# A change to a kernel

A Trainium2 kernel in raw Bass. Each change is traced through the code before it is run; then its result is given, and at the end why.

## The inputs

From the reference program:

~~~python
D_MODEL = 1024
BATCH = 1
SEQ = 512
DEPTH = 1
CHUNK = 64
N_HEADS_A = 4
HEAD_DIM_A = 64
WIDTH_A = N_HEADS_A * 2 * HEAD_DIM_A
Q_BLOCK = 128
N_HEADS_B = 8
HEAD_DIM_B = 64
WIDTH_B = N_HEADS_B * HEAD_DIM_B
N_PREV_CHUNKS = 8
REL_CLIP = 128
IN_COLS = 3 * WIDTH_A + 3 * WIDTH_B + 2 * D_MODEL
N_EXPERTS = 32
TOP_K = 4
D_FF = 1024
SWIGLU_ALPHA = 1.702
SWIGLU_LIMIT = 7.0
EXPERT_BLOCK = 128
DEEPNORM_ALPHA = (2 * DEPTH) ** 0.25
DEEPNORM_BETA = (8 * DEPTH) ** -0.25
LN_EPS = 1e-5
HEAD_DIM = D_MODEL // 16
NSA_HEADS = 6
NSA_KV_GROUPS = 2
NSA_HPG = NSA_HEADS // NSA_KV_GROUPS
CMP_BLOCK = 32
CMP_STRIDE = 16
CMP_HIDDEN = 2 * HEAD_DIM
SLC_BLOCK = 64
SLC_TOPN = 16
WINDOW = 512
NSA_QBLOCK = 64
FORCE_BONUS = 1000.0
NEG_BIG = -1e30
LB_FLOOR = 1e-30
SB_HEADS = 4
SB_QBLOCK = 128
HG_HEADS = 6
HG_KDIM = HEAD_DIM
HG_VDIM = HEAD_DIM
HG_CHUNK = 64
NUM_BUCKETS = 32
MAX_DISTANCE = 128
D_NSA = NSA_HEADS * HEAD_DIM
D_KV = NSA_KV_GROUPS * HEAD_DIM
D_SB = SB_HEADS * HEAD_DIM
def setup_inputs(seed=0):
    out = dict(first_inputs(seed))
    for name, value in second_inputs(seed + 1).items():
        if name != "x":
            out[name + "_2"] = value
    return out
def setup_inputs(seed=0):
    import zlib
    import numpy as np
    out = dict(_drawn_inputs(seed))
    spreads = {}
    factors = {'b_gate': 8.0,
     'lambda_q1': 24.477,
     'lambda_k1': 3.869,
     'lambda_q2': 4.906,
     'lambda_k2': 6.718,
     'subln_w': 5.452,
     'rel_bias': 8.0,
     'w_branch_b': 3.459,
     'b_router': 8.0,
     'b_exp_in': 8.0,
     'b_exp_out': 8.0,
     'cmp_pos_2': 8.0,
     'w_ck1_2': 5.547,
     'w_ck2_2': 5.529,
     'hg_norm_w_2': 5.943,
     'rel_bias_2': 5.089,
     'ln_b_2': 2.667}
    for name, (base, spread) in spreads.items():
        noise = np.random.default_rng([zlib.crc32(name.encode()), seed]).standard_normal(out[name].shape)
        drawn = base * np.exp(spread * noise) if base else spread * noise
        out[name] = jnp.asarray(drawn.astype(out[name].dtype))
    for name, factor in factors.items():
        out[name] = (out[name] * factor).astype(out[name].dtype)
    return out
~~~

## The kernel

This version passes the check below. Parts that the changes do not touch are left out, as marked.

~~~python
import concourse.bass as bass
from concourse import mybir
from contextlib import ExitStack
F32 = mybir.dt.float32
BF16 = mybir.dt.bfloat16
F32R = mybir.dt.float32r
I32 = mybir.dt.int32
U32 = mybir.dt.uint32
ALU = mybir.AluOpType
ACT = mybir.ActivationFunctionType
AX = mybir.AxisListType
ds = bass.ds
P = 128
D = 1024
S = 512
NT = S // P
# ... lines 17 to 22 left out
HD = 64
WA = 512
NE, TOPK, FF = 32, 4, 1024
BLOCK = 128
MAX_BLOCKS = 48
SLOTS = S * TOPK
# ... lines 29 to 35 left out
N_CMP = 31
# ... lines 37 to 41 left out
HG_UNITS, HG_W = 3, 384
# ... lines 43 to 50 left out
        self.nc, self.name, self.stack, self.spent = nc, name, ExitStack(), spent
# ... lines 52 to 56 left out
    def sb(self, name, shape, dt=F32):
        return self.stack.enter_context(self.nc.sbuf_tensor(f"{self.name}_{name}", shape, dt))
    def overlaid(self, name, shape):
        return overlaid(self.nc, self.stack, f"{self.name}_{name}", shape)
    def sem(self, name):
        if self.spent is None:
            return self.stack.enter_context(self.nc.semaphore(f"{self.name}_{name}"))
        self.spent.append(self.nc.alloc_semaphore(f"{self.name}_{name}"))
        return self.spent[-1]
# ... lines 66 to 74 left out
        for name, count in counts.items():
            self.done[name] += count
def statistics(nc, k, i, halves=(0, 1)):
# ... lines 78 to 96 left out
class FirstNorm:
    def __init__(self, nc, k, A, alibi):
        self.nc, self.k, self.A, self.alibi = nc, k, A, alibi
    def spread(self, sp):
        k = self.k
        spread_row(sp, k.z_band, k.band_row, k.band_stored)
        sp.dma_start(k.hg_mask[:, :], self.A["c_mask"]).then_inc(k.mask_in, 16)
    def exponents(self, act):
        self.nc.scalar.activation(self.k.lam_exp[:, :], self.k.lam_sum[:, :], ACT.Exp).then_inc(self.k.lam_ready, 1)
# ... lines 106 to 194 left out
def setup_stage(nc, k, A, alibi):
    with Stage(nc, "setup") as st:
        rb, onehot, table = st.sb("rb", [8, 257]), st.sb("onehot", [32, 512]), st.sb("table", [32, 6])
# ... lines 198 to 266 left out
def attention_pe(nc, pe, k, items, b, u, between=()):
    N, between = items.n, list(between)
    per_step = -(-len(between) // (N + PV_LAG - BETWEEN_LAG))
    at = b["tiles_done"] + u * N
    for t in range(N + PV_LAG):
# ... lines 272 to 289 left out
        if 0 <= n < N:
# ... lines 291 to 294 left out
            col, width = it["out"]
# ... lines 296 to 301 left out
def attention_dve(nc, dve, k, items, b, u, copy_out):
    N = items.n
# ... lines 304 to 334 left out
def attention_act(nc, act, k, items, b, u):
    N = items.n
    at = b["tiles_done"] + u * N
    for t in range(N + COPY_LAG):
# ... lines 339 to 344 left out
        if 0 <= n < N:
            blocks = items.blocks(n)
            rows, cols = blocks[0][1], len(blocks) * P
# ... lines 348 to 363 left out
def wait_carrier(engine, carrier):
    engine.tensor_tensor(carrier[:, 0:1], carrier[:, 1:2], carrier[:, 1:2], ALU.add)
UNIT_SEMS = ("w_in", "w_hi", "w_split", "projected", "evacuated", "v_hi", "v_lo", "v_ps", "v_sb", "zeroed")
def heads_stage(nc, name, k, units, load, projections, items, values, place, copy_out, keys=None):
    with Stage(nc, name) as st:
# ... lines 369 to 372 left out
        w_in, w_hi, w_split, projected, evacuated, v_hi, v_lo, v_ps, v_sb, zeroed = (k.units[x] for x in UNIT_SEMS)
# ... lines 374 to 426 left out
        def _(act):
# ... lines 428 to 440 left out
            with act.Fori(0, units) as u:
                act.wait_ge(projected, projected0 + u * projections + projections)
                for m in range(2):
                    rows = slice(HD * m, HD * m + HD)
# ... lines 445 to 474 left out
def first_attention_stage(nc, name, k, w, first_q, first_k, bias, shared_v, scale, out):
    with Stage(nc, name + "_heads") as st:
# ... lines 477 to 480 left out
        for i in range(NT):
            for m in range(2):
                col = 0 if shared_v else HD * m
# ... lines 484 to 674 left out
OUTPUT_SEMS = ("w0_in", "w1_in", "w0_hi", "m_hi", "m_lo", "w_hi", "w_lo", "product", "added")
# ... lines 676 to 683 left out
def output_stage(nc, name, k, w_dram, m_t, m_lower, x):
    o = k.output.done["w0_in"]
    with Stage(nc, name) as st:
# ... lines 687 to 689 left out
        _, w1_in, _, m_hi, m_lo, w_hi, w_lo, product, added = (k.output[n] for n in OUTPUT_SEMS)
# ... lines 691 to 734 left out
PIECES, INNER = 12, 8
LOADED, SPLIT = 8, 4
def weight_piece(A, e, h):
    col, pair = ((h // 4) * FF, h % 4) if h < INNER else (0, h - INNER)
    w = A["w_exp_in" if h < INNER else "w_exp_out"][0].rearrange("e (k p) n -> e p k n", p=P)
    return w[ds(e, 1), :, 2 * pair:2 * pair + 2, col:col + FF].rearrange("o p k n -> (o p) k n")
def route_stage(nc, k, A, r):
    with Stage(nc, "route", k.spent) as st:
# ... lines 743 to 750 left out
        dest, picked = st.sb("dest", [P, NT, NE]), st.sb("picked", [P, NT, TOPK, NE])
# ... lines 752 to 758 left out
        ones, earlier, iota = (st.sb(n, [P, P], BF16) for n in ("ones", "earlier", "iota"))
        before = st.sb("before", [P, MAX_BLOCKS, NE])
        rest, slots, token, row, isnone = (st.sb(n, [P, MAX_BLOCKS]) for n in ("rest", "slots", "token", "row", "isnone"))
# ... lines 762 to 772 left out
        def _(sp):
            sp.dma_start(wr[:, :, :], A["w_router"][0].rearrange("(k p) n -> p k n", p=P)).then_inc(wr_in, 16)
            sp.dma_start(br[:, :], A["b_router"].rearrange("o n -> n o")).then_inc(br_in, 16)
            for g in range(4):
                rows, half = full[32 * g:32 * g + 32, :], slice(512 * (g // 2), 512 * (g // 2) + 512)
# ... lines 778 to 825 left out
        def _(dve):
# ... lines 827 to 836 left out
            for g in (1, 3):
                rows = r.bias[32 * g:32 * g + 32, :]
# ... lines 839 to 933 left out
def experts_stage(nc, k, A, r):
    with Stage(nc, "moe", k.spent) as st:
# ... lines 936 to 961 left out
        def each_pair(eng, iteration, last, before=None):
# ... lines 963 to 1026 left out
        def _(pe):
# ... lines 1028 to 1035 left out
            def add_bias(p, bank):
                for c in range(2):
                    rows = slice(64 * c, 64 * c + 64)
                    nc.tensor.matmul(k.bank[bank + c][:, :], sel[p][rows, :], r.bias[rows, 256 * bank:256 * bank + 512],
                                     start=True, stop=False)
            def products(n, s, h, bank, hi, lo):
                u, pair = h % SPLIT, h % 4
                pe.wait_ge(lo_ready, n + 1)
                for t in range(2):
                    f = 2 * pair + t
                    for c in range(2):
                        to, cols = k.bank[bank + c][:, :], slice(512 * c, 512 * c + 512)
# ... lines 1048 to 1089 left out
        def _(act):
# ... lines 1091 to 1102 left out
            def upper_part(s, h, loads, free):
# ... lines 1104 to 1106 left out
                nc.scalar.copy(upper[h % SPLIT][:, :, :], ring[s][:, :, :]).then_inc(hi_ready, 1)
# ... lines 1108 to 1136 left out
        def _(dve):
            def tokens_lo(ready):
                for half in range(2):
                    part = slice(4 * half, 4 * half + 4)
                    dve.wait_ge(x_hi_ready, ready + half)
                    nc.vector.tensor_tensor(x_lo[:, part, :].rearrange("p t n -> p (t n)"), k.bank[6 + half][:, :],
                                            x_hi[:, part, :].bitcast(F32).rearrange("p t n -> p (t n)"),
                                            ALU.subtract).then_inc(x_lo_ready, 1)
            def before():
                dve.drain().then_inc(y_free, 1)
            def select(j, p):
                nc.vector.tensor_scalar(sel[p][:, :], k.const[:, C_P + 1:C_P + 2].to_broadcast([P, P]),
                                        r.expert[:, ds(j, 1)], None, ALU.is_equal).then_inc(sel_ready, 1)
# ... lines 1150 to 1165 left out
            def activations_lo(half, ready):
                part = slice(4 * half, 4 * half + 4)
                dve.wait_ge(a_hi_ready, ready)
                nc.vector.tensor_tensor(a_lo[:, part, :].rearrange("p t n -> p (t n)"), k.bank[6 + half][:, :],
                                        a_hi[:, part, :].bitcast(F32).rearrange("p t n -> p (t n)"),
                                        ALU.subtract).then_inc(a_lo_ready, 1)
            def lower_part(n, s, h):
                dve.wait_ge(hi_ready, n + 1)
                nc.vector.tensor_tensor(lower[s][:, :, :], ring[s][:, :, :],
                                        upper[h % SPLIT][:, :, :].bitcast(F32), ALU.subtract).then_inc(lo_ready, 1)
# ... lines 1176 to 1207 left out
def combine_stage(nc, k, r, x):
    with Stage(nc, "combine") as st:
        ys = [st.sb(f"ys{i}", [P, TOPK, D]) for i in range(NT - 1)]
        first_added = st.sem("first_added")
        y_in = [st.sem(f"y{i}_in") for i in range(NT)]
        rows = k.y_slots[0:SLOTS, :].rearrange("(i p c) n -> i p c n", p=P, c=TOPK)
        block = st.block()
        @block.sync
        def _(sp):
            for i in range(NT):
                if i == NT - 1:
                    sp.wait_ge(first_added, 1)
                for c in (0, 2):
                    sp.dma_start(ys[i % (NT - 1)][:, c:c + 2, :], rows[i][:, c:c + 2, :]).then_inc(y_in[i], 16)
# ... lines 1222 to 1236 left out
def nsa_keys_stage(nc, k, A, n, scratch):
# ... lines 1238 to 1240 left out
    with Stage(nc, "nsakv") as st:
# ... lines 1242 to 1255 left out
        w_in, pos_in, table_in = k.split["w_in"], st.sem("pos_in"), st.sem("table_in")
        c1_in = [st.sem("ck1_in"), st.sem("cv1_in")]
        hi_ready, lo_ready = k.split["hi_ready"], k.split["lo_ready"]
        projected, evacuated, blocks = k.split["projected"], k.split["copied"], st.sem("blocks")
        hid_ps, arg_ready, tanh_ready, hid_ready = (st.sem(x) for x in ("hid_ps", "arg_ready", "tanh_ready", "hid_ready"))
        cmp_ps, nat_ps = st.sem("cmp_ps"), st.sem("nat_ps")
        block = st.block()
        @block.sync
        def _(sp):
# ... lines 1265 to 1271 left out
            for c, name in enumerate(("w_ck1_2", "w_cv1_2")):
                w_halves = A[name][0].rearrange("(a l d) h -> a d l h", a=2, d=HD)
                for a in range(2):
                    sp.dma_start(w1[c][HD * a:HD * a + HD, :, :], w_halves[a]).then_inc(c1_in[c], 16)
# ... lines 1276 to 1282 left out
        def _(act):
            act.wait_ge(k.ahead_in, k.ahead_loads)
            for c in range(4):
                if c == 3:
                    act.wait_ge(w_in, w0 + 48)
                nc.scalar.copy(up[c][:, :, :], raws[c]).then_inc(hi_ready, 1)
            nc.scalar.copy(up_nat[:, :, :], wnat[:, :, :]).then_inc(hi_ready, 1)
            for c in range(2):
                act.wait_ge(projected, p0 + c + 1)
                for g in range(2):
                    rows = slice(HD * g, HD * g + HD)
# ... lines 1294 to 1296 left out
            for c, dst in enumerate((n.ks_t, n.kw_t)):
                act.wait_ge(projected, p0 + c + 3)
                nc.scalar.copy(dst[:, :], k.bank[2 + c][:, :]).then_inc(evacuated, 1)
# ... lines 1300 to 1305 left out
            act.wait_ge(arg_ready, 1)
# ... lines 1307 to 1337 left out
        def _(dve):
# ... lines 1339 to 1358 left out
            nc.vector.tensor_tensor(t[:, :], t[:, :], hid[:, :], ALU.mult).then_inc(arg_ready, 1)
# ... lines 1360 to 1367 left out
def nsa_attention_stage(nc, k, A, n, out):
    w2 = A["w_in_2"][0]
    with Stage(nc, "nsa_heads") as st:
        q = [st.sb(f"q{g}", [P, S]) for g in range(2)]
        tiles = []
        for i in range(NT):
            for g in range(2):
                for br in range(3):
                    keys = N_CMP if br == 0 else (i + 1) * P
                    kt = (n.kc_t, n.ks_t, n.kw_t)[br]
                    if br == 0:
                        first = BW - 481 - P * i
                        cols = slice(first, first + 16 * (N_CMP - 1) + 1, 16)
                    else:
                        cols = slice((NT - 1 - i) * P, S)
# ... lines 1383 to 1405 left out
def stick_breaking_stage(nc, k, A, out_t):
# ... lines 1407 to 1412 left out
    with Stage(nc, "sb") as st:
# ... lines 1414 to 1420 left out
        projected, qk_sb, v_sb = k.split["projected"], k.split["copied"], st.sem("v_sb")
        z_ps, z_copied, z_abs, z_exp, log_ready = (st.sem(x) for x in ("z_ps", "z_copied", "z_abs", "z_exp", "log_ready"))
        rest_ready, between, sum_ready, a_exp, o_ps = (st.sem(x) for x in (
# ... lines 1424 to 1440 left out
        def _(pe):
# ... lines 1442 to 1448 left out
            def scores(pair):
                for j in range(NT):
                    for m in range(2):
                        rows = slice(HD * m, HD * m + HD)
# ... lines 1453 to 1462 left out
            def sum_between(s):
                pe.wait_ge(rest_ready, s + 1)
                for j in range(NT):
                    to = place(s, j)
# ... lines 1467 to 1474 left out
            def weigh(s):
                pe.wait_ge(a_exp, s + 1)
                rows, cols = slice(HD * (s % 2), HD * (s % 2) + HD), slice(HD * s, HD * s + HD)
# ... lines 1478 to 1480 left out
                last.then_inc(o_ps, 1)
# ... lines 1482 to 1510 left out
        def _(act):
            def evacuate(m, bank):
                n = PROJECTIONS[m]
                act.wait_ge(projected, p0 + m + 1)
                nc.scalar.activation(qk[:, n, :], k.bank[bank][:, :], ACT.Copy,
                                     scale=HD ** -0.5 if n < 2 else 1.0).then_inc(qk_sb, 1)
# ... lines 1517 to 1521 left out
            def exp(s):
                act.wait_ge(z_abs, s + 1)
                nc.scalar.activation(t[s][:, :], t[s][:, :], ACT.Exp, scale=-1.0).then_inc(z_exp, 1)
            act.wait_ge(k.ahead_in, ahead_loads)
            for n in PROJECTIONS:
                nc.scalar.copy(up_qk[:, :, n * P:(n + 1) * P], k.ahead[:, :, n * P:(n + 1) * P]).then_inc(hi_ready, 1)
            act.wait_ge(w_in, w0 + 16)
            nc.scalar.copy(up_v[:, :, :], raw_v[:, :, :]).then_inc(hi_ready, 1)
# ... lines 1530 to 1538 left out
            nc.scalar.copy(v[:, 0:2, :].rearrange("p i n -> p (i n)"), k.bank[6][:, :]).then_inc(v_sb, 1)
# ... lines 1540 to 1544 left out
            nc.scalar.copy(v[:, 2:4, :].rearrange("p i n -> p (i n)"), k.bank[7][:, :]).then_inc(v_sb, 1)
# ... lines 1546 to 1548 left out
            for s in range(HEADS):
                act.wait_ge(sum_ready, s + 1)
                nc.scalar.activation(z[s][:, :], z[s][:, :], ACT.Exp).then_inc(a_exp, 1)
        @block.vector
        def _(dve):
# ... lines 1554 to 1576 left out
            def arguments(s):
                dve.wait_ge(between, s + 1)
                for part, bank in zip(PARTS, parts(s)):
                    last = nc.vector.tensor_tensor(z[s][:, part], z[s][:, part], bank, ALU.subtract)
                last.then_inc(sum_ready, 1)
# ... lines 1582 to 1591 left out
            for pair in range(2):
                dve.wait_ge(o_ps, 2 * pair + 2)
                nc.vector.tensor_copy(out_t[:, pair, :], k.bank[6 + pair][:, :])
    k.split.counted(hi_ready=5, lo_ready=5, projected=6, w_in=16, copied=4)
def hgrn_gates_stage(nc, k, A, h):
    w2, ahead_loads = A["w_in_2"][0], k.ahead_loads
    h0, l0, p0, w0, c0 = (k.split.done[x] for x in ("hi_ready", "lo_ready", "projected", "w_in", "copied"))
    with Stage(nc, "hgates") as st:
# ... lines 1600 to 1605 left out
        ls, t1, t2 = h.qe, h.kd_t, h.kd
        zeros = st.sb("zeros", [P, P])
        q_in, v_in, hi_ready, lo_ready = k.split["w_in"], k.split["late_in"], k.split["hi_ready"], k.split["lo_ready"]
        arg_ready, act_done, kd_ps = (st.sem(x) for x in ("arg_ready", "act_done", "kd_ps"))
        projected, q_sb = k.split["projected"], k.split["copied"]
        edge_exp, kd_ready = st.sem("edge_exp"), st.sem("kd_ready")
        block = st.block()
        @block.sync
        def _(sp):
            sp.dma_start(raws[1], column_tiles(w2, HGQ, HG_W)).then_inc(q_in, 16)
            sp.wait_ge(projected, p0 + HG_UNITS)
            sp.dma_start(raws[2], column_tiles(w2, HGI, HG_W)).then_inc(v_in, 16)
        @block.tensor
        def _(pe):
            for n in range(2):
                pe.wait_ge(lo_ready, l0 + n + 1)
                for u in range(HG_UNITS):
# ... lines 1623 to 1627 left out
            for i, bank in enumerate((6, 7, 3, 4)):
                if i == 2:
                    pe.wait_ge(q_sb, c0 + HG_UNITS)
# ... lines 1631 to 1634 left out
            pe.wait_ge(kd_ready, 1)
            for u in range(HG_UNITS):
                for c in range(NT):
                    last = nc.tensor.transpose(k.bank[u][:, c * P:(c + 1) * P], h.kd[:, u, c * P:(c + 1) * P], k.ident)
                last.then_inc(kd_ps, 1)
        @block.scalar
        def _(act):
            for n, loaded in enumerate(((k.ahead_in, ahead_loads), (q_in, w0 + 16))):
                act.wait_ge(*loaded)
                nc.scalar.copy(up[n], raws[n]).then_inc(hi_ready, 1)
            act.wait_ge(arg_ready, 1)
            nc.scalar.activation(t1[:, :, :], t1[:, :, :], ACT.Exp)
            act.drain()
            nc.scalar.activation(t1[:, :, :], t1[:, :, :], ACT.Ln, bias=1.0).then_inc(act_done, 1)
            act.wait_ge(v_in, 16)
            nc.scalar.copy(up[2], raws[2]).then_inc(hi_ready, 1)
            for u in range(HG_UNITS):
                act.wait_ge(projected, p0 + HG_UNITS + u + 1)
# ... lines 1653 to 1666 stand in the diff
                nc.scalar.copy(h.kd_t[:, u, :], k.bank[u][:, :])
        @block.vector
        def _(dve):
            nc.vector.memset(zeros[:, :], 0.0)
            def lower(n):
                dve.wait_ge(hi_ready, h0 + n + 1)
                split_lower(nc.vector, raws[n], up[n], w[n].lo).then_inc(lo_ready, 1)
            lower(0)
            lower(1)
            for u in range(HG_UNITS):
                dve.wait_ge(projected, p0 + u + 1)
# ... lines 1678 to 1689 stand in the diff
            dve.drain()
            negative_abs(nc, t2[:, :, :], t1[:, :, :], t2[:, :, :])
            dve.drain().then_inc(arg_ready, 1)
            nc.vector.tensor_scalar(ls[:, :, :], ls[:, :, :], LOG_FLOOR, None, ALU.max)
            dve.drain()
            dve.wait_ge(act_done, 2)
            nc.vector.tensor_tensor(ls[:, :, :], ls[:, :, :], t2[:, :, :], ALU.add)
            dve.drain()
            for u in range(HG_UNITS):
                for c in range(NT):
# ... lines 1700 to 1853 stand in the diff
    h0, l0, p0, w0, c0 = (k.split.done[x] for x in ("hi_ready", "lo_ready", "projected", "w_in", "copied"))
    with Stage(nc, "silu") as st:
        places = [(k.ahead[:, :, P * f:P * f + P], k.ahead_lower[:, :, P * f:P * f + P]) for f in range(3)]
        places += [tuple(x[:, :, :] for x in st.overlaid(f"raw{f}", [P, NK, P])) for f in range(3, NK)]
# ... lines 1858 to 1860 left out
        sg = st.sb("sg", [P, 2, S])
        w_in = [k.split["w_in"], k.split["late_in"]]
        hi_ready, lo_ready = k.split["hi_ready"], k.split["lo_ready"]
        z_ps, sg_ready, gated = k.split["projected"], st.sem("sg_ready"), st.sem("gated")
# ... lines 1865 to 1887 left out
        def _(act):
            for f in range(NK + 4):
                if f < NK:
                    if f == 0:
                        act.wait_ge(k.ahead_in, ahead_loads)
                    elif f == 3:
                        act.wait_ge(w_in[0], w0 + 32)
                    elif f == 5:
# ... lines 1896 to 1898 left out
                    nc.scalar.copy(up[f % 4], raws[f]).then_inc(hi_ready, 1)
# ... lines 1900 to 1917 left out
def store_stage(nc, k, out):
    with Stage(nc, "store") as st:
        stored = st.sem("stored")
# ... lines 1921 to 1930 left out
    pass
def program(nc, A, out):
    k = Kernel()
    k.spent = []
# ... lines 1935 to 1943 stand in the diff
        k.gain, k.shift = sb("gain", [P, D]), sb("shift", [P, D])
        k.x_parts = Split(sb("x_hi", [P, NK, S], F32R)[:, :, :], sb("x_lo", [P, NK, S], F32R)[:, :, :])
        k.ahead, k.ahead_lower = overlaid(nc, stack, "ahead", [P, NK, 512])
        k.ahead_tiles, k.ahead_lower_tiles = (x[:, :, :].rearrange("p k (a b) -> p (k a) b", b=P)
                                              for x in (k.ahead, k.ahead_lower))
        k.ahead_in, k.ahead_loads = stack.enter_context(nc.semaphore("ahead_in")), 0
# ... lines 1950 to 1954 left out
        k.row_stored, k.band_stored, k.t5_stored, k.mask_in, k.lam_ready = (
            stack.enter_context(nc.semaphore(n)) for n in ("row_stored", "band_stored", "t5_stored", "mask_in", "lam_ready"))
        k.band_table_in = stack.enter_context(nc.semaphore("band_table_in"))
        k.h1 = nc.dram_tensor("h1", (S, D), F32, kind="Internal").ap()
        k.y_slots = nc.dram_tensor("y_slots", (SLOTS + P, D), F32, kind="Internal").ap()
        k.norm = SharedSemaphores(nc, stack, "norm", NORM_SEMS)
        k.attention = SharedSemaphores(nc, stack, "attention", ATTENTION_SEMS)
        k.units = SharedSemaphores(nc, stack, "units", UNIT_SEMS)
        k.split = SharedSemaphores(nc, stack, "split", ("hi_ready", "lo_ready", "projected", "w_in", "late_in", "copied"))
        k.heads = SharedSemaphores(nc, stack, "heads", HEADS_SEMS)
        k.output = SharedSemaphores(nc, stack, "output", OUTPUT_SEMS)
# ... lines 1966 to 1968 left out
        with ExitStack() as mixer:
            def msb(name, shape, dt=F32):
                return mixer.enter_context(nc.sbuf_tensor(name, shape, dt))
            oa_t, ob_t = (Split(msb(f"{n}_upper", [P, 4, S], F32R)[:, :, :], lower[:, :, :], whole[:, :, :])
                          for n in ("oa_t", "ob_t") for whole, lower in [overlaid(nc, mixer, n, [P, 4, S])])
            band_table = nc.alloc_sbuf_tensor_at("band_table", [P, 8, S], F32, offset=nc.sbuf_base - 4 * 8 * S)
# ... lines 1975 to 1978 left out
            with ExitStack() as s2:
                table = s2.enter_context(nc.sbuf_tensor("alibi_table", [P, 4, S], F32))
                oa = s2.enter_context(nc.sbuf_tensor("oa", [P, NT, WA], F32))
# ... lines 1982 to 1999 left out
            m_t, m_lower = overlaid(nc, mixer, "m_t", [P, NK, S])
# ... lines 2001 to 2005 left out
        with ExitStack() as moe:
            def rsb(name, shape, dt=F32):
                return moe.enter_context(nc.sbuf_tensor(name, shape, dt))
            r = Kernel()
            r.weight, r.expert = rsb("weight", [P, NT, TOPK]), rsb("expert", [P, MAX_BLOCKS])
            r.expert_i = rsb("expert_i", [P, MAX_BLOCKS + 1], I32)
            r.row, r.token = rsb("row", [P, MAX_BLOCKS], U32), rsb("token", [P, MAX_BLOCKS + 2], U32)
            r.bias = rsb("bias", [P, 3 * 512], F32R)
            r.ring, r.lower = zip(*(overlaid(nc, moe, f"piece{s}", [P, 2, FF]) for s in range(LOADED)))
            r.piece_in = [moe.enter_context(nc.semaphore(f"piece{s}_in")) for s in range(LOADED)]
# ... lines 2016 to 2022 left out
        with ExitStack() as mixer:
            def msb(name, shape, dt=F32):
                return mixer.enter_context(nc.sbuf_tensor(name, shape, dt))
            m_t, m_lower = overlaid(nc, mixer, "mixed_t", [P, NK, S])
            with ExitStack() as s2:
                def nsb(name, shape, dt=F32):
                    return s2.enter_context(nc.sbuf_tensor(name, shape, dt))
                n = Kernel()
                n.table = nsb("t5_table", [P, 6, BW])
                n.ks_t, n.kw_t, n.kc_t = nsb("ks_t", [P, S]), nsb("kw_t", [P, S]), nsb("kc_t", [P, N_CMP])
# ... lines 2033 to 2037 left out
                transpose_heads_stage(nc, "nsat", k, o_nsa[:, :, :], m_t[:, 0:3, :],
                                      ahead=lambda sp: load_ahead(sp, k, column_tiles(w2, SBQ, 512)))
            stick_breaking_stage(nc, k, A, m_t[:, 3:5, :])
            with ExitStack() as s2:
# ... lines 2042 to 2049 stand in the diff
                hgrn_stage(nc, k, h, o_hg)
                transpose_heads_stage(nc, "hgt", k, o_hg[:, :, :], m_t[:, 5:8, :], 6,
                                      A["hg_norm_w_2"][0].rearrange("(c p) -> p c", p=P), RMS_EPS,
                                      ahead=lambda sp: load_ahead(sp, k, column_tiles(w2, Z2, HG_W)))
            k.w_upper = msb("w2_upper", [P, NK, 512], F32R)
# ... lines 2055 to 2058 left out
def constants():
    import numpy as np
    p, f = np.arange(P)[:, None], np.arange(P)[None, :]
    c = np.zeros((P, C_END), np.float32)
    c[:, C_ID:C_ID + P] = p == f
    c[:, C_GT:C_GT + P] = p > f
    c[:, C_LT:C_LT + P] = p < f
    c[:, C_ONE:C_ONE + P] = 1.0
    c[:, C_IOTA:C_IOTA + P] = f
    c[:, C_DIST:C_DIST + S] = -np.abs(p - np.arange(S)[None, :] + S - P)
# ... lines 2069 to 2084 stand in the diff
    from concourse import mybir
    from concourse.bass_utils import run_bass_kernel_spmd
    nc = bacc.Bacc("TRN2", target_bir_lowering=False, num_devices=1)
    arrays, A = {}, {}
    for name, value in {**inputs, **constants()}.items():
        a = np.ascontiguousarray(value)
        arrays[f"in_{name}_dram"] = a
        A[name] = nc.dram_tensor(f"in_{name}_dram", a.shape, mybir.dt.from_np(a.dtype), kind="ExternalInput").ap()
    out = nc.dram_tensor("out_0_dram", (1, S, D), mybir.dt.float32, kind="ExternalOutput").ap()
# ... lines 2094 to 2096 left out
~~~

## The check

Each version is built for the chip and then run in the instruction-level simulator with its race detector on. The run must end, and the outputs must be finite and agree with the reference within bounds. A version can fail by a data race, a semaphore race, a deadlock, NaN or inf, wrong values, a read of memory that it has not written, or a refusal by the build. The simulator fills memory that was never written with NaN and refuses most reads of bytes that still belong to an earlier tile.

## Change 1, to the kernel above

~~~diff
--- before.py
+++ after.py
@@ -1653,14 +1653,14 @@
                 nc.scalar.copy(h.q[:, u, :], k.bank[3 + u][:, :]).then_inc(q_sb, 1)
             act.wait_ge(arg_ready, 2)
             nc.scalar.activation(t2[:, :, :], t2[:, :, :], ACT.Exp)
-            nc.scalar.activation(h.key[:, :, :], h.key[:, :, :], ACT.Exp)
+            nc.scalar.activation(h.key[:, :, :], h.bk[:, :, :], ACT.Exp)
             act.drain()
             nc.scalar.activation(t2[:, :, :], t2[:, :, :], ACT.Ln, bias=1.0).then_inc(act_done, 1)
             for i, bank in enumerate((6, 7, 3, 4)):
                 act.wait_ge(projected, p0 + 2 * HG_UNITS + i + 1)
                 nc.scalar.copy(h.v[:, i, :], k.bank[bank][:, 0:HG_W])
             act.wait_ge(arg_ready, 3)
-            nc.scalar.activation(h.kd[:, :, :], h.kd[:, :, :], ACT.Exp)
+            nc.scalar.activation(h.kd[:, :, :], h.kd[:, :, :], ACT.Exp).then_inc(kd_ready, 1)
             nc.scalar.activation(h.eb[:, :, :], h.b[:, :, :], ACT.Exp).then_inc(edge_exp, 1)
             for u in range(HG_UNITS):
                 act.wait_ge(kd_ps, u + 1)
@@ -1678,12 +1678,12 @@
                 nc.vector.tensor_scalar(ls[:, u, :], k.bank[u][:, :], 0.0, None, ALU.min)
                 dve.drain()
                 negative_abs(nc, t1[:, u, :], k.bank[u][:, :], ls[:, u, :])
-                nc.vector.tensor_tensor(h.key[:, u, :], ls[:, u, :], k.bank[u][:, :], ALU.subtract)
+                nc.vector.tensor_tensor(h.bk[:, u, :], ls[:, u, :], k.bank[u][:, :], ALU.subtract)
             dve.drain().then_inc(arg_ready, 1)
             lower(2)
             dve.wait_ge(act_done, 1)
             nc.vector.tensor_tensor(ls[:, :, :], ls[:, :, :], t1[:, :, :], ALU.subtract)
-            nc.vector.tensor_tensor(h.key[:, :, :], h.key[:, :, :], t1[:, :, :], ALU.subtract)
+            nc.vector.tensor_tensor(h.bk[:, :, :], h.bk[:, :, :], t1[:, :, :], ALU.subtract)
             dve.drain()
             nc.vector.tensor_scalar(t1[:, :, :], ls[:, :, :], LOG_FLOOR, None, ALU.subtract)
             nc.vector.tensor_scalar(t2[:, :, :], ls[:, :, :], LOG_FLOOR, 0.0, ALU.subtract, ALU.min)
@@ -1700,154 +1700,173 @@
                     chunk = slice(c * P, (c + 1) * P)
                     nc.vector.tensor_tensor_scan(h.b[:, u, chunk], ls[:, u, chunk], zeros[:, :], 0.0, ALU.add, ALU.add)
             dve.drain()
-            kd, b = (x[:, :, :].rearrange("p u (c t) -> p (u c) t", t=P) for x in (h.kd, h.b))
-            nc.vector.tensor_tensor(kd, b[:, :, P - 1:P].to_broadcast([P, HG_UNITS * NT, P]), b, ALU.subtract)
+            nc.vector.tensor_tensor(h.bk[:, :, :], h.b[:, :, :], h.bk[:, :, :], ALU.subtract)
+            dve.drain()
+            kd, b, bk = (x[:, :, :].rearrange("p u (c t) -> p (u c) t", t=P) for x in (h.kd, h.b, h.bk))
+            nc.vector.tensor_tensor(kd, b[:, :, P - 1:P].to_broadcast([P, HG_UNITS * NT, P]), bk, ALU.subtract)
             dve.drain().then_inc(arg_ready, 1)
             dve.wait_ge(edge_exp, 1)
-            nc.vector.tensor_tensor(h.kd[:, :, :], h.kd[:, :, :], h.key[:, :, :], ALU.mult).then_inc(kd_ready, 1)
             dve.wait_ge(q_sb, c0 + HG_UNITS)
             nc.vector.tensor_tensor(h.qe[:, :, :], h.eb[:, :, :], h.q[:, :, :], ALU.mult)
     k.split.counted(hi_ready=3, lo_ready=3, projected=2 * HG_UNITS + NT, w_in=16, copied=HG_UNITS)
 def hgrn_stage(nc, k, h, out):
-    LEVELS = 8
+    LEVELS = (6, 5, 4, 3, 2, 1, 0)
+    DIAGONAL, N = 6, len(LEVELS)
+    HALF, ALL = HG_UNITS * NT * HD, HG_UNITS * S
     with Stage(nc, "hg") as st:
-        lev = [st.sb(f"lev{x}", [P, S]) for x in range(2)]
-        left = [[st.sb(f"left{x}{m}", [P, S]) for m in range(2)] for x in range(2)]
-        att = [st.sb(f"att{m}", [P, S]) for m in range(2)]
-        states, carrier = st.sb("states", [P, NT - 1, P]), st.sb("carrier", [P, 1])
-        pool_carrier = st.sb("pool_carrier", [P, 2])
-        kd_t, qe, picked = st.sb("kd_t", [P, S]), st.sb("qe", [P, S]), st.sem("picked")
-        diff_ready, lev_exp, lev_ready, lev_ps, lev_done = (st.sem(x) for x in (
-            "diff_ready", "lev_exp", "lev_ready", "lev_ps", "lev_done"))
-        grown, states_ready, o_ps, o_sb = (st.sem(x) for x in ("grown", "states_ready", "o_ps", "o_sb"))
+        flat = [x[:, :, :].rearrange("p u t -> p (u t)") for x in (h.q, h.key, h.b, h.bk)]
+        q, key, b, bk = flat
+        lev = [h.kd[:, :, :].rearrange("p u t -> p (u t)")] + [st.sb(f"lev{x}", [P, ALL])[:, :] for x in range(1, 3)]
+        near, att = st.sb("near", [P, 2 * HALF]), st.sb("att", [P, 2 * HG_UNITS * NT, P])
+        states = st.sb("states", [P, NT - 1, HG_UNITS, HD])
+        arg_ready, lev_exp, lev_ready, lev_ps, lev_done = (st.sem(x) for x in (
+            "arg_ready", "lev_exp", "lev_ready", "lev_ps", "lev_done"))
+        far_done, grown, states_ready, zeroed, att_ready, o_ps = (st.sem(x) for x in (
+            "far_done", "grown", "states_ready", "zeroed", "att_ready", "o_ps"))
         block = st.block()
+        def product(g):
+            return k.psum[:, 2048 * (g % 2):2048 * (g % 2) + 2048].rearrange("p (m x) -> p m x", m=2)
+        def halves(x, n):
+            v4 = x.rearrange("p (b s t) -> p b s t", s=2, t=1 << n)
+            return v4[:, :, 0, :], v4[:, :, 1, :]
+        def spread(x):
+            return x.rearrange("p (m h t) -> p m h t", m=2, t=HD)
+        def o_place(m):
+            return out[:, :, :].rearrange("p c (u m e) -> p u m c e", u=HG_UNITS, e=HD)[:, :, m, :, :]
         @block.gpsimd
         def _(pool):
-            nc.gpsimd.memset(pool_carrier[:, :], 0.0)
-            pool.drain()
-            with pool.Fori(0, HG_UNITS) as u:
-                pool.wait_ge(o_sb, u + 1)
-                wait_carrier(nc.gpsimd, pool_carrier)
-                nc.gpsimd.tensor_copy(kd_t[:, :].unsqueeze(1), h.kd_t[:, ds(u, 1), :])
-                nc.gpsimd.tensor_copy(qe[:, :].unsqueeze(1), h.qe[:, ds(u, 1), :])
-                pool.drain().then_inc(picked, 1)
+            nc.gpsimd.memset(near[:, :], 0.0)
+            nc.gpsimd.memset(att[:, :, :], 0.0).then_inc(zeroed, 1)
         @block.tensor
         def _(pe):
-            with pe.Fori(0, HG_UNITS) as u:
-                pe.wait_ge(o_sb, u + 1)
-                pe.wait_ge(picked, u + 1)
-                for c in range(NT - 1):
-                    last = nc.tensor.matmul(k.bank[4][:, c * P:(c + 1) * P],
-                                            kd_t[:, c * P:(c + 1) * P],
-                                            h.v[:, c, ds(u * P, P)], start=True, stop=True)
-                last.then_inc(grown, 1)
-                for n in range(LEVELS):
-                    pe.wait_ge(lev_ready, u * LEVELS + n + 1)
-                    if n >= 2:
-                        pe.wait_ge(lev_done, u * LEVELS + n - 1)
-                    for m in range(2):
-                        for c in range(NT):
-                            chunk = slice(c * P, (c + 1) * P)
-                            last = nc.tensor.matmul(k.bank[2 * (n % 2) + m][:, chunk], left[n % 2][m][:, chunk],
-                                                    lev[n % 2][:, chunk], start=True, stop=True)
-                    last.then_inc(lev_ps, 1)
-                pe.wait_ge(states_ready, u + 1)
-                pe.wait_ge(lev_done, u * LEVELS + LEVELS)
-                for c in range(NT):
-                    chunk = slice(c * P, (c + 1) * P)
+            def near_products(g, left, right):
+                to = product(g)
+                for x in range(HG_UNITS * NT):
+                    for i in range(2):
+                        cols = slice(x * P + HD * i, x * P + HD * i + HD)
+                        for m in range(2):
+                            rows = slice(HD * m, HD * m + HD)
+                            last = nc.tensor.matmul(to[HD * i:HD * i + HD, m, x * HD:x * HD + HD],
+                                                    left[rows, cols], right[rows, cols], start=True, stop=True)
+                last.then_inc(lev_ps, 1)
+            def far_products(g, both):
+                to = product(g)
+                for x in range(HG_UNITS * NT):
                     for m in range(2):
                         rows = slice(HD * m, HD * m + HD)
-                        to = k.bank[5][:, c * P + HD * m:c * P + HD * m + HD]
-                        last = nc.tensor.matmul(to, att[m][:, chunk], h.v[:, c, ds(u * P + HD * m, HD)],
+                        last = nc.tensor.matmul(to[0:HD, m, x * HD:x * HD + HD], both[rows, x * P:x * P + HD],
+                                                both[rows, x * P + HD:x * P + P], start=True, stop=True)
+                last.then_inc(lev_ps, 1)
+            near_products(0, key, q)
+            for c in range(NT - 1):
+                for u in range(HG_UNITS):
+                    x = c * HG_UNITS + u
+                    for m in range(2):
+                        rows = slice(HD * m, HD * m + HD)
+                        last = nc.tensor.matmul(k.psum[rows, 2048 + x * HD:2048 + x * HD + HD],
+                                                h.kd_t[:, u, c * P + HD * m:c * P + HD * m + HD],
+                                                h.v[:, c, u * P + HD * m:u * P + HD * m + HD], start=True, stop=True)
+            last.then_inc(grown, 1)
+            pe.wait_ge(states_ready, 1)
+            for t, n in enumerate(LEVELS):
+                pe.wait_ge(lev_ready, t + 1)
+                if t == 2:
+                    pe.wait_ge(far_done, 1)
+                elif t > 2:
+                    pe.wait_ge(lev_done, t - 2)
+                if t == 0:
+                    far_products(t + 1, lev[t % 3])
+                else:
+                    near_products(t + 1, lev[t % 3], lev[t % 3])
+            for m in range(2):
+                pe.wait_ge(att_ready, m + 1)
+                rows = slice(HD * m, HD * m + HD)
+                for u in range(HG_UNITS):
+                    for c in range(NT):
+                        x = u * NT + c
+                        to = product(N + 1)[:, m, x * HD:x * HD + HD]
+                        last = nc.tensor.matmul(to, att[:, m * HG_UNITS * NT + x, :],
+                                                h.v[:, c, u * P + HD * m:u * P + HD * m + HD],
                                                 start=True, stop=c == 0)
                         if c:
-                            last = nc.tensor.matmul(to, qe[:, chunk], states[:, c - 1, rows], start=False, stop=True)
+                            last = nc.tensor.matmul(to, h.qe[rows, u, c * P:(c + 1) * P], states[rows, c - 1, u, :],
+                                                    start=False, stop=True)
                 last.then_inc(o_ps, 1)
         @block.scalar
         def _(act):
-            with act.Fori(0, HG_UNITS) as u:
-                for n in range(LEVELS - 1):
-                    act.wait_ge(diff_ready, u * (LEVELS - 1) + n + 1)
-                    nc.scalar.activation(lev[n % 2][:, :], lev[n % 2][:, :], ACT.Exp).then_inc(lev_exp, 1)
+            for t in range(N):
+                act.wait_ge(arg_ready, t + 1)
+                nc.scalar.activation(lev[t % 3], lev[t % 3], ACT.Exp).then_inc(lev_exp, 1)
+                if t == 2:
+                    act.wait_ge(lev_ps, 2)
+                    act.wait_ge(zeroed, 1)
+                    nc.scalar.copy(att[0:HD, :, HD:P].rearrange("p (m h) t -> p m h t", m=2),
+                                   product(1)[0:HD, :, 0:HALF].rearrange("p m (h t) -> p m h t", t=HD))\
+                        .then_inc(far_done, 1)
+            act.wait_ge(lev_done, N - 1)
+            for i in range(2):
+                rows = slice(HD * i, HD * i + HD)
+                last = nc.scalar.copy(att[rows, 0:HG_UNITS * NT, HD * i:HD * i + HD],
+                                      spread(near[:, :])[rows, 0, :, :])
+            last.then_inc(att_ready, 1)
+            act.wait_ge(o_ps, 1)
+            nc.scalar.copy(o_place(0), product(N + 1)[:, 0, 0:HALF].rearrange("p (u c e) -> p u c e", u=HG_UNITS, e=HD))
         @block.vector
         def _(dve):
+            def arguments(t):
+                n = LEVELS[t]
+                earlier, later = halves(b, n)
+                middle = earlier[:, :, (1 << n) - 1:1 << n].to_broadcast([P, ALL >> (n + 1), 1 << n])
+                to_earlier, to_later = halves(lev[t % 3], n)
+                if t >= 3:
+                    dve.wait_ge(lev_ps, t - 1)
+                nc.vector.tensor_tensor(to_earlier, middle, halves(bk, n)[0], ALU.subtract)
+                nc.vector.tensor_tensor(to_later, later, middle, ALU.subtract).then_inc(arg_ready, 1)
+            def queries(t):
+                dve.wait_ge(lev_exp, t + 1)
+                later = halves(lev[t % 3], LEVELS[t])[1]
+                nc.vector.tensor_tensor(later, later, halves(q, LEVELS[t])[1], ALU.mult).then_inc(lev_ready, 1)
+            def take(g, n, m=slice(0, 2)):
+                dve.wait_ge(lev_ps, g + 1)
+                count = len(range(2)[m])
+                mask = k.hg_mask[:, n * HD:n * HD + HD].unsqueeze(1).unsqueeze(1)\
+                    .to_broadcast([P, count, HG_UNITS * NT, HD])
+                return nc.vector.copy_predicated(spread(near[:, :])[:, m, :, :], mask,
+                                                 product(g)[:, m, 0:HALF].rearrange("p m (h t) -> p m h t", t=HD))
+            arguments(0)
+            arguments(1)
             dve.wait_ge(k.mask_in, 16)
-            nc.vector.memset(states[:, :, :], 0.0)
+            dve.wait_ge(zeroed, 1)
+            take(0, DIAGONAL)
+            dve.wait_ge(grown, 1)
+            added = k.psum[:, 2048:2048 + (NT - 1) * HG_UNITS * HD].rearrange("p (c u e) -> p c u e", u=HG_UNITS, e=HD)
+            nc.vector.tensor_copy(states[:, 0, :, :], added[:, 0, :, :])
+            for c in range(1, NT - 1):
+                dve.drain()
+                decay = h.eb[:, :, c * P + P - 1:c * P + P].to_broadcast([P, HG_UNITS, HD])
+                nc.vector.tensor_tensor(states[:, c, :, :], states[:, c - 1, :, :], decay, ALU.mult)
+                dve.drain()
+                last = nc.vector.tensor_tensor(states[:, c, :, :], states[:, c, :, :], added[:, c, :, :], ALU.add)
+            last.then_inc(states_ready, 1)
+            for t in range(N):
+                queries(t)
+                if t + 2 < N:
+                    arguments(t + 2)
+                dve.drain()
+                if t >= 2:
+                    take(t, LEVELS[t - 1]).then_inc(lev_done, 1)
+            dve.drain()
             for m in range(2):
-                nc.vector.memset(att[m][:, :], 0.0)
-                for x in range(2):
-                    nc.vector.memset(left[x][m][:, :], 0.0)
-            dve.drain().then_inc(o_sb, 1)
-            with dve.Fori(0, HG_UNITS) as u:
-                def unit(x):
-                    return x[:, ds(u, 1), :].rearrange("p o n -> p (o n)")
-                def halves(x, n):
-                    v4 = x.rearrange("p (b s t) -> p b s t", s=2, t=1 << n)
-                    return v4[:, :, 0, :], v4[:, :, 1, :]
-                def exponents(n):
-                    earlier, later = halves(unit(h.b), n)
-                    middle = earlier[:, :, (1 << n) - 1:1 << n].to_broadcast([P, S >> (n + 1), 1 << n])
-                    to_earlier, to_later = halves(lev[n % 2][:, :], n)
-                    if n >= 2:
-                        dve.wait_ge(lev_ps, u * LEVELS + n - 1)
-                    nc.vector.tensor_tensor(to_earlier, middle, earlier, ALU.subtract)
-                    nc.vector.tensor_tensor(to_later, later, middle, ALU.subtract)
-                    dve.drain().then_inc(diff_ready, 1)
-                def factors(n):
-                    dve.wait_ge(lev_exp, u * (LEVELS - 1) + n + 1)
-                    earlier, later = halves(lev[n % 2][:, :], n)
-                    for m in range(2):
-                        rows = slice(HD * m, HD * m + HD)
-                        nc.vector.tensor_tensor(halves(left[n % 2][m][:, :], n)[0][rows], earlier[rows],
-                                                halves(unit(h.key), n)[0][rows], ALU.mult)
-                    nc.vector.tensor_tensor(later, later, halves(unit(h.q), n)[1], ALU.mult)
-                    dve.drain().then_inc(lev_ready, 1)
-                def itself():
-                    dve.wait_ge(lev_ps, u * LEVELS + LEVELS - 2)
-                    nc.vector.memset(carrier[:, :], 0.0)
-                    for m in range(2):
-                        rows = slice(HD * m, HD * m + HD)
-                        nc.vector.tensor_copy(left[1][m][rows, :], unit(h.key)[rows])
-                    nc.vector.tensor_copy(lev[1][:, :], unit(h.q))
-                    dve.drain().then_inc(lev_ready, 1)
-                def take(n):
-                    dve.wait_ge(lev_ps, u * LEVELS + n + 1)
-                    nc.vector.memset(carrier[:, :], 0.0)
-                    mask = k.hg_mask[:, n * P:(n + 1) * P].unsqueeze(1).to_broadcast([P, NT, P])
-                    for m in range(2):
-                        nc.vector.copy_predicated(att[m][:, :].rearrange("p (c t) -> p c t", t=P), mask,
-                                                  k.bank[2 * (n % 2) + m][:, :].rearrange("p (c t) -> p c t", t=P))
-                    dve.drain().then_inc(lev_done, 1)
-                exponents(0)
-                exponents(1)
-                dve.wait_ge(grown, u + 1)
-                for c in range(NT - 1):
-                    for m in range(2):
-                        rows = slice(HD * m, HD * m + HD)
-                        added = k.bank[4][rows, c * P + HD * m:c * P + HD * m + HD]
-                        if c == 0:
-                            nc.vector.tensor_copy(states[rows, c, rows], added)
-                        else:
-                            nc.vector.scalar_tensor_tensor(
-                                out=states[rows, c, rows], in0=states[rows, c - 1, rows],
-                                scalar=unit(h.eb)[rows, c * P + P - 1:c * P + P], in1=added,
-                                op0=ALU.mult, op1=ALU.add)
-                    dve.drain()
-                dve.drain().then_inc(states_ready, 1)
-                factors(0)
-                for n in range(2, LEVELS + 1):
-                    if n == LEVELS:
-                        itself()
-                    else:
-                        factors(n - 1)
-                        if n < LEVELS - 1:
-                            exponents(n)
-                    take(n - 2)
-                take(LEVELS - 1)
-                dve.wait_ge(o_ps, u + 1)
-                nc.vector.memset(carrier[:, :], 0.0)
-                nc.vector.tensor_copy(out[:, :, ds(u * P, P)], k.bank[5][:, :].rearrange("p (c e) -> p c e", e=P))
-                dve.drain().then_inc(o_sb, 1)
+                take(N, LEVELS[N - 1], slice(m, m + 1)).then_inc(lev_done, 1)
+            dve.drain()
+            for i in range(2):
+                rows = slice(HD * i, HD * i + HD)
+                last = nc.vector.tensor_copy(att[rows, HG_UNITS * NT:2 * HG_UNITS * NT, HD * i:HD * i + HD],
+                                             spread(near[:, :])[rows, 1, :, :])
+            last.then_inc(att_ready, 1)
+            dve.wait_ge(o_ps, 2)
+            nc.vector.tensor_copy(o_place(1), product(N + 1)[:, 1, 0:HALF].rearrange("p (u c e) -> p u c e",
+                                                                                     u=HG_UNITS, e=HD))
 def silu_stage(nc, k, A, m_t):
     w2, ahead_loads = A["w_in_2"][0], k.ahead_loads
     FIRST = [Z2 + P * c for c in range(3)] + [SBZ + P * c for c in range(2)] + [HGZ + P * c for c in range(3)]
@@ -1935,9 +1954,10 @@
     with ExitStack() as stack:
         def sb(name, shape, dt=F32):
             return stack.enter_context(nc.sbuf_tensor(name, shape, dt))
-        k.bank = [stack.enter_context(nc.psum_tensor(f"bank{n}", [P, 512], F32)) for n in range(8)]
+        k.psum = stack.enter_context(nc.psum_tensor("bank", [P, 8 * 512], F32))
+        k.bank = [k.psum[:, 512 * n:512 * n + 512] for n in range(8)]
         k.const = sb("const", [P, C_END])
-        k.hg_mask = sb("hg_mask", [P, 8 * P], I32)
+        k.hg_mask = sb("hg_mask", [P, 7 * HD], I32)
         k.ident = k.const[:, C_ID:C_ID + P]
         k.neg_lam, k.lam_sum, k.lam_exp = sb("neg_lam", [P, 1]), sb("lam_sum", [P, 2]), sb("lam_exp", [P, 2])
         k.x, k.stats = sb("xs", [P, NT, D]), sb("stats", [P, NT, 12])
@@ -2042,8 +2062,8 @@
                 def hsb(name, shape):
                     return s2.enter_context(nc.sbuf_tensor(name, shape, F32))
                 h = Kernel()
-                h.q, h.key, h.b, h.eb, h.kd, h.kd_t, h.qe = (
-                    hsb(f"hgrn_{x}", [P, HG_UNITS, S]) for x in ("q", "key", "b", "eb", "kd", "kd_t", "qe"))
+                h.q, h.key, h.b, h.bk, h.eb, h.kd, h.kd_t, h.qe = (
+                    hsb(f"hgrn_{x}", [P, HG_UNITS, S]) for x in ("q", "key", "b", "bk", "eb", "kd", "kd_t", "qe"))
                 h.v = hsb("hg_v", [P, NT, HG_W])
                 hgrn_gates_stage(nc, k, A, h)
                 o_hg = hsb("o_hg", [P, NT, HG_W])
@@ -2069,16 +2089,17 @@
     c[:, C_P] = np.arange(P)
     c[:, C_P + 1] = np.arange(P) % NE
     c[:, C_P + 2] = np.arange(P) + SLOTS + 1
-    mask = np.zeros((P, 8, P), np.int32)
-    mask[:, 7] = p == f
-    for n in range(7):
-        mask[:, n] = ((p ^ f) >> n == 1) & (f > p)
+    row, col = p % HD, np.arange(HD)[None, :]
+    mask = np.zeros((P, 7, HD), np.int32)
+    mask[:, 6] = row == col
+    for n in range(6):
+        mask[:, n] = ((row ^ col) >> n == 1) & (col > row)
     n = 511 - np.arange(512)
     large = 16 + (np.log(np.maximum(n, 1).astype(np.float32) / np.float32(16.0))
                   / np.float32(np.log(8.0)) * np.float32(16.0)).astype(np.int32)
     bucket = np.where(n < 16, n, np.clip(large, 0, 31))
     onehot = (np.arange(32)[:, None] == bucket[None, :]).astype(np.float32)
-    return {"c_f32": c, "c_mask": mask.reshape(P, 8 * P), "c_onehot": onehot}
+    return {"c_f32": c, "c_mask": mask.reshape(P, 7 * HD), "c_onehot": onehot}
 def kernel(**inputs):
     import numpy as np
     import concourse.bacc as bacc
~~~

### Trace

1. Hunks in order.
   - Gates, scalar: `h.key = Exp(h.bk)` replaces an in-place Exp. The Exp of `h.kd` now increments `kd_ready`.
   - Gates, vector: the log of the key goes into `h.bk`. Then `h.bk = h.b - h.bk`, and `kd` is the chunk's last `b` minus `bk`. The multiply that incremented `kd_ready` goes.
   - `hgrn_stage`: the three-trip loop becomes straight code over all units. New are `lev[0..2]` (`lev[0]` is `h.kd`), `near`, `att` [P,24,128], `states` [P,3,3,64], and the semaphores `arg_ready`, `lev_exp`, `lev_ready`, `lev_ps`, `lev_done`, `far_done`, `grown`, `states_ready`, `zeroed`, `att_ready`, `o_ps`.
   - `program`: one tensor `k.psum` [P,4096], with `k.bank` as slices of it. `hg_mask` shrinks to 7*64 columns and `h.bk` is allocated.
   - `constants`: the mask has seven 64-wide levels.

2. Gates, `h.bk`. Is it overwritten while the scalar engine reads it? The read `activation(h.key, h.bk, Exp)` precedes a drain and the Ln that makes `act_done` 2. The vector engine waits `act_done` 2 before `h.bk = h.b - h.bk`. The first write is in the unit loop, before `arg_ready` 1, so nothing reads it unwritten. With bk = b - log key, kd = b_end - b + log key, so Exp gives the old product. Closed.

3. Gates, `kd_ready`. The PE waits `kd_ready` 1, now met by the Exp of `h.kd` itself, the last writer. The transposes write banks 0 to 2. Their vector reads precede `arg_ready` 3, which the Exp waits for. One engine increments `kd_ready`. Closed.

4. PSUM places. `product(g)` is columns 0..2047 for even g (banks 0-3) and 2048..4095 for odd g (banks 4-7). Head m starts at 1024*m and uses 768 columns. Each 64-column output sits inside one bank, since 512/64 = 8. `grown` uses 2048 + 64*x with x up to 8, so banks 4 and 5.
   Do different row tiles share a bank? In `near_products` the contraction rows are 64*m. m=0 goes to banks 0/1 (or 4/5) and m=1 to 2/3 (or 6/7). Within a bank only the column tile, 64*i, changes. The Trainium skill's PSUM page forbids different row tiles of one tiling mode in one bank and quadrant at the same time, and allows column tiles on disjoint partitions. The `grown` matmuls contract over all 128 partitions. In the output group the pair for m=0 stays in banks 0/1 and m=1 in 2/3. Each accumulation group ends before the next `start=True`. Closed.

5. Reuse of the products. `lev_ps` is g+1 after product g.
   - Step t=0 writes product 1 (banks 4-7) after `states_ready` 1. The vector engine has then read `added` in banks 4 and 5.
   - t=1 writes product 2 into banks 0-3. `take(0, DIAGONAL)` precedes `states_ready` on the vector queue, with drains between.
   - t=2 writes product 3 into 4-7 after `far_done`, which the scalar copy of product 1 increments.
   - t=3 writes product 4 after `lev_done` 1, from `take(2)`. t=6 writes product 7 after `lev_done` 4, from `take(5)`.
   - Output product 8 uses banks 0-3. Their last reader is `take(6)`, `lev_done` 5, and the scalar engine waits 6 before its `att_ready` increment.
   Closed for that ordering.

6. Reuse of `lev`. `arguments(t)` for t=3 waits `lev_ps` 2, which is product 1 made from `lev[0]` at PE step 0. For t=6 it waits 5, product 4 from step 3. The scalar Exp waits `arg_ready` t+1, and `queries(t)` waits `lev_exp` t+1. The PE waits `lev_ready` t+1, which follows both. Does this hang? At t=2 the vector engine waits `lev_ps` 3, which needs `lev_ready` 2, incremented by `queries(1)`. Closed.

7. `near` and `att` first writes. The pool zeroes both and increments `zeroed` on the second memset. The vector engine waits it before `take(0)`; the scalar engine waits it before the far copy. The far block `att[0:64, :, 64:128]` is disjoint from the two diagonal blocks. The scalar copies read `near` columns 0..767 after `lev_done` 6, made by `take(7, m=0)`. `take(7, m=1)` writes columns 768..1535 meanwhile. Closed on bytes.

8. Legality. `copy_predicated` takes one data input from PSUM, with a mask in SBUF. Its patterns are partition plus three free dimensions. `states` at c=1 and 2 uses `added` as its only PSUM input. GpSimd touches only SBUF. Nothing is refused here. The SBUF total cannot be formed, because allocations are left out.

9. `att_ready`. Which increments can meet each wait? Two engines increment it:
   - Scalar, after `act.wait_ge(lev_done, N - 1)`: two copies into `att[rows, 0:12, ...]`, then `last.then_inc(att_ready, 1)`.
   - Vector, after both final takes and a drain: two copies into `att[rows, 12:24, ...]`, then `last.then_inc(att_ready, 1)`.
   The PE does `pe.wait_ge(att_ready, m + 1)`. For m=0 it waits for 1 and then reads `att[:, 0:12, :]`, which the scalar copies write. For m=1 it waits for 2.

10. Is the vector increment ordered after the scalar one? Between `take(7, m=0)` (`lev_done` 6) and its increment the vector engine does `take(7, m=1)`, a drain and two copies. None of these waits on a scalar semaphore. Its next wait is `o_ps` 2, after the increment. The scalar engine needs only `lev_done` 6 before its copies and waits on nothing from the vector copies. So the value 1 may come from either engine. If it is the vector's, the PE multiplies `att[:, 0:12, :]` while the scalar copies are still writing its diagonal blocks.

11. Does timing order them? The scalar work is two copies of 768 elements, and the vector work is a 768-element take from PSUM plus two copies. These are similar lengths, and durations are no ordering anyway. The suspicion stands. It is the sort of wait that different increments can meet.

12. Remaining semaphores. `arg_ready`, `lev_ready`, `lev_done` and `states_ready` come from the vector engine only. `lev_exp` and `far_done` come from scalar, `lev_ps`, `grown` and `o_ps` from the PE, and `zeroed` from the pool. For the output copies, scalar reads banks 0/1 after `o_ps` 1 while the PE writes 2/3, and the vector engine reads 2/3 after `o_ps` 2. Closed.

13. Weighing. Arithmetic, PSUM reuse and buffer rotation hold up in the printed lines. The one fault is `att_ready`, incremented by two unordered engines and waited on at 1. The ambiguity exists on every schedule. The possible data race on `att` follows from that same wait, so the forecast is a semaphore race on `att_ready`.

Verdict before the run: it fails with a semaphore race (chance of passing: 7 in 100).

### Result

The version failed with a semaphore race.

~~~text
SemaphoreRace: PE (I-8460) waits for semaphore $223 hg_att_ready >= 1, which can be met by Activation (I-8524) (incremented it to 1) and also by DVE (I-8599) (incremented it to 2): on hardware the wait may pass after either.
~~~

## Trying a fix

Step 10 found this fault: the PE wait for `hg_att_ready` >= 1, meant for Activation's I-8524, can be met by DVE's I-8599. The repair must order the vector increment after the scalar one. A vector wait on `att_ready` 1 does so without another semaphore.

~~~diff
--- before.py
+++ after.py
@@ -1860,4 +1860,5 @@
                 take(N, LEVELS[N - 1], slice(m, m + 1)).then_inc(lev_done, 1)
             dve.drain()
+            dve.wait_ge(att_ready, 1)
             for i in range(2):
                 rows = slice(HD * i, HD * i + HD)
~~~

The vector engine's own increment comes after its new wait, so only the scalar one can meet it. That makes the scalar increment first for the PE as well. No deadlock follows: the scalar copies need `lev_done` 6, which the first final take supplies before the new wait. The count stays 2 and no space is added. The remaining risk is a second race or a wrong value in the rewritten stage that this message hid. Chance of passing: 88 in 100.

The patched version passed the check.

The run confirms that the added wait lets only the scalar increment meet the PE's wait for 1; the patched version was not run on a chip. The patch cures the fault with more order than needed: the vector engine's two copies into `att`, on parts of `att` and `near` that the scalar copies do not use, now wait for those copies. The try's statement that the repair must order the vector increment after the scalar one is too strict: ordering it after the PE's wait for 1, or giving each producer its own semaphore, would also remove the fault. The overlap of the copies is given up; the change is otherwise kept, and the printed lines show no other place to mend.

## Why change 1 failed

The deciding rule is that an increment which a wait did not count, and which can meet the wait in place of a counted one, is harmless only if it is ordered after the wait or after the increments that the wait did count. The message supplies the two candidates, and the code shows neither order between them. The wait for 2 needs both and was sound.

A run on the chip could give wrong values. The Trainium skill's architecture page says engines synchronise only through semaphores, so the PE could read diagonal blocks that still hold the pool's zeros. Before the change, the PE read `att` after waits on `lev_done` and `states_ready`, each raised by the vector engine alone.

The trace in hindsight. Steps 9 and 10 decided it.

Step 1 lists eleven semaphores as new, but the removed lines already declare seven of those names: `lev_exp`, `lev_ready`, `lev_ps`, `lev_done`, `grown`, `states_ready` and `o_ps`. Nothing later rests on it.

Step 10 has one false detail: "Its next wait is `o_ps` 2". The take for `m=1` first runs `dve.wait_ge(lev_ps, g + 1)`, which is 8. The preceding take has already met that wait and only the PE raises it, so the missing order stands.

Step 11's "similar lengths" is an estimate with no timing shown; the step rightly does not rest on it.

Step 8 left the SBUF total open because allocations are left out. The patched version, which adds one wait and no storage, settles that doubt for the build. Its pass also bears out, in the simulator, the PSUM, `lev` and `near` orders that steps 4 to 7 closed.

To carry over. When a rewrite lets two engines each fill part of a buffer and increment one semaphore, check that a wait for less than the total cannot be met by the other engine's increment; otherwise order that other increment after the wait or after the increments that the wait counts, or give each producer its own semaphore.
